# A change to a kernel

A Trainium2 kernel in raw Bass for eight cores. Each change is traced through the code before it is run; then its result is given, and at the end why.

## The inputs

From the reference program:

~~~python
D_MODEL = 1024
BATCH = 8
SEQ = 2048
DEPTH = 1
D_CONF = D_MODEL // 2
D_SC = D_MODEL // 2
GROUP = 128
CONF_KERNEL = 31
SC_KERNEL = 3
N_BRANCH = 2
D_FF = int(math.ceil(8 * D_MODEL / 3 / 256) * 256)
D_IN = 2 * D_CONF + 3 * D_SC + N_BRANCH * D_MODEL
RMS_EPS = 1e-6
LN_EPS = 1e-5
kernel_name = "hybrid_conformer_shortconv_gated_adaln_block"
def setup_inputs(seed: int = 0) -> dict:
    key = jax.random.key(seed)
    ks = jax.random.split(key, 24)
    L, D = DEPTH, D_MODEL
    n = lambda k, shape, s: (jax.random.normal(k, shape, jnp.float32) * s)
    return {
        "x": n(ks[0], (BATCH, SEQ, D), 1.0),
        "c": n(ks[1], (BATCH, D), 1.0),
        "w_ada": n(ks[2], (L, D, 6 * D), 0.3 * D ** -0.5),
        "b_ada": n(ks[3], (L, 6 * D), 0.02),
        "norm1_g": 1.0 + n(ks[4], (L, D), 0.02),
        "w_in": n(ks[5], (L, D, D_IN), D ** -0.5),
        "b_glu": n(ks[6], (L, 2 * D_CONF), 0.02),
        "conf_dw_w": n(ks[7], (L, CONF_KERNEL, D_CONF), CONF_KERNEL ** -0.5),
        "conf_dw_b": n(ks[8], (L, D_CONF), 0.02),
        "conf_ln_g": 1.0 + n(ks[9], (L, D_CONF), 0.02),
        "conf_ln_b": n(ks[10], (L, D_CONF), 0.02),
        "conf_w_out": n(ks[11], (L, D_CONF, D), D_CONF ** -0.5),
        "conf_b_out": n(ks[12], (L, D), 0.02),
        "sc_dw_w": n(ks[13], (L, SC_KERNEL, D_SC), SC_KERNEL ** -0.5),
        "sc_w_out": n(ks[14], (L, D_SC, D), D_SC ** -0.5),
        "b_gate": n(ks[15], (L, N_BRANCH * D), 0.02),
        "w_o": n(ks[16], (L, D, D), D ** -0.5),
        "norm2_g": 1.0 + n(ks[17], (L, D), 0.02),
        "w_gu": n(ks[18], (L, D, 2 * D_FF), D ** -0.5),
        "w_down": n(ks[19], (L, D_FF, D), D_FF ** -0.5),
        "final_g": 1.0 + n(ks[20], (D,), 0.02),
    }
~~~

## The kernel

This version passes the check below. Parts that the changes do not touch are left out, as marked.

~~~python
from contextlib import ExitStack
import numpy as np
import concourse.bass as bass
import concourse.mybir as mybir
from concourse.bass_utils import run_bass_kernel_spmd
F32 = mybir.dt.float32
BF16 = mybir.dt.bfloat16
ALU = mybir.AluOpType
AF = mybir.ActivationFunctionType
NCORES = 8
S = 2048
TU = 512
# ... lines 13 to 17 left out
NH = (512, 384)
NP = 11
TCUT = ((0, 6), (6, 9), (9, 10), (10, 11))
CHAIN = ((0, 1, 2, 3, 4, 5, 6, 7), (1, 0, 3, 2, 5, 4, 7, 6), (0, 1, 2, 3, 4, 5, 6, 7), (1, 0, 3, 2, 5, 4, 7, 6), (0, 1, 2, 3, 4, 5, 6, 7))
# ... lines 22 to 24 left out
O_XS, O_H, O_VEC, O_CST, O_MOD, O_GM, O_BP, M = 0, 65536, 98304, 99344, 100176, 100368, 100432, 100480
# ... lines 26 to 32 left out
O_CVP, O_GCS, O_ACC = M + 16384, M + 32896, M + 36992
O_MIX, O_GSB, O_GY = M + 16384, M + 57472, M + 105728
O_AB, O_SG, O_OT, O_OT3 = M + 16384, M + 81920, M + 102400, 0
O_N2, O_N2SQ, O_SUMB = M + 94208, M + 86016, M + 61440
O_HW = O_H + 10240
# ... lines 38 to 44 stand in the diff
NWR, NOT, NOTB = 4, 4, 6
class Book:
    def __init__(self):
        self.known, self.noted, self.count = {}, {}, {}
    def again(self):
# ... lines 50 to 54 left out
    def at(self, *key):
        return self.known[key] if self.known else ("mm", 0)
# ... lines 57 to 59 left out
    def wait_ge(self, sem, n):
        if self.had.get(sem, 0) < n:
            self.had[sem] = n
            self.e.wait_ge(self.sems[sem], n)
def _order():
# ... lines 65 to 67 left out
    def step():
        if pend:
            s.append(pend.pop(0))
    def flush():
        while pend:
# ... lines 73 to 75 left out
    def ln(r):
        pend.extend([("ln_a", r), ("ln_b", r)] + [("ln_s", j, r) for j in range(4)])
# ... lines 78 to 83 left out
    def sc(j, r, hook=()):
        s.append(("sc_g", j, r))
        s.extend(hook)
# ... lines 87 to 94 left out
    def bg_start():
        s.append(("bg_c",))
        for _ in range(NRING):
            bg_dma()
    def bg_step():
        if bg["dot"] < NBG:
# ... lines 101 to 103 left out
            if bg["dot"] == NBG:
                s.append(("bg_end",))
                s.extend([("xr", r) for r in range(2)])
# ... lines 107 to 165 left out
    def next_load():
        n = place["n"]
        if n < len(loads) - 4:
            s.append(("load",) + loads[n] + ("CDAB"[n % 4],))
        if n == len(loads) - 5:
            s.extend([("load",) + loads[n + 1 + i] + ("H%d" % i,) for i in range(4)])
        place["n"] += 1
    def gu(j, r):
        s.append(("gu", j, r))
    def wo(r, after):
# ... lines 176 to 181 left out
        for (i, (m, rr)) in enumerate(o):
            s.append(("wo", m, rr))
            if r > 0:
                s.extend([("pr2", q, r - 1) for q in ({0: (0,), 1: (1,), 2: (2, 3)} if r == 1 else {q: (q,) for q in range(4)}).get(i, ())])
            if rr == 3 and m in (3, 7):
                next_load()
# ... lines 188 to 190 left out
    def appliers(kind, r):
        left = [(kind, r, k) for k in range(KD)]
        def one():
            if left:
                s.append(left.pop(0))
        return left, one
    def pipeline(units, sq, st, ap):
# ... lines 198 to 200 left out
        s.extend([(st, 0), (sq, 1)])
        for r in range(2, NR):
            left, one = appliers(ap, r - 2)
            units(r, one)
            while left:
# ... lines 206 to 208 left out
            s.extend([(st, r - 1), (sq, r)])
    pipeline(wo, "sq2", "st2", "h2")
    def sums(h, q):
        return [("ss", h, q, i) for i in range(4)]
    def pairs(h, c):
        return [("tt", h, c, i) for i in range(4)]
    def group(h, q):
        s.append(("dga", h, q))
        if q < 3:
            s.extend(sums(h, q + 1))
        s.append(("dgb", h, q))
        s.extend([("sqf", 2 * h + 1, 2 * q + 1), ("sqf", 2 * h + 1, 2 * q), ("sqf", 2 * h, 2 * q), ("sqf", 2 * h, 2 * q + 1)])
    def ffn(h, rest):
        todo, gsum = [], []
        tsum = [("ht", h, x, i) for x in range(4) for i in range(2)]
        def tick(j, r):
            if j == 0 and h == 1:
                s.append(("stf", r - 2))
            elif rest:
                s.append(rest.pop(0))
                if h == 0 and j < 3 and s[-1][2] in (1, 2, 3, 4) and s[-1][1] == 2:
# ... lines 230 to 273 stand in the diff
    for q in range(4):
        group(0, q)
        next_load()
        next_load()
# ... lines 278 to 281 left out
    for m in range(KD):
        s.extend([("dt", m), ("sqf", 4, m)])
        if m < 2:
            s.append(("stf", 3 - m))
        elif m == 2:
            s.extend([("sm", 0), ("sm", 1)])
        else:
            s.append(("sm", m - 1))
        for _ in range(3 if m else 0):
            if rest:
                s.append(rest.pop(0))
    s.append(("sm", KD - 1))
    s.append(("stf", 4))
    s.extend([("out", 4, k) for k in range(KD)])
    return s
ORDER = _order()
SLOT_OF = {(t[1], t[2]): t[3] for t in ORDER if t[0] == "load"}
SLOT_OF.update({("w8", 0): "A", ("w8", 1): "B", ("w8", 2): "E"})
LOAD_AFTER = {
    ("w8", 3): [("ua", 1, 3)], ("w8", 4): [("ua", 3, 3)], ("w8", 5): [("sc_b", 2, 3)],
    ("w8", 6): [("sc_b", 3, 3)], ("w8", 7): [("gb", 1, 3)], ("w8", 8): [("gb", 3, 3)], ("w8", 9): [("gb", 5, 3)],
# ... lines 303 to 310 stand in the diff
    if _s[0] == "H":
        LOAD_AFTER[_k, _i] = [("gv", 21, 3)]
    else:
        _all = [t[1:] for t in ORDER if t[0] == "load" and t[3] == _s]
        LOAD_AFTER[_k, _i] = [LAST_USE[_all[_all.index((_k, _i, _s)) - 1][:2]]]
SC_SLOT = "EAB"
SC_W8 = (2, 3, 4)
SEMS = (
# ... lines 319 to 323 left out
    "zeroed", "csilu", "setup", "square_a", "square_d", "rstd", "xhat", "dot", "modul", "h_act", "h_dve", "h_pool",
    "sigm", "u_out", "stap", "conv_act", "conv_bf", "ln_act", "ln_dve", "s_out", "gcopy", "sc_dve", "sc_act",
    "d_sp0", "d_sp2", "d_sp3", "d_bk", "h_sum", "g_sum", "g_copy", "g_part", "d_back0", "d_back1", "t_out", "s_sum", "first_a", "part",
    "gate_sig", "gate_dve", "mix_out", "bg_silu", "bg_dve", "x_out", "norm_dve", "silu_g", "ff_out", "o_tile",
)
def emit(book):
# ... lines 330 to 336 left out
    w_d = {"w8": din("w8", [22, 128, 4096]), "w4": din("w4", [2, 128, 4096]), "wd": din("wd", [8, 128, 2816])}
    w_d.update({"w8b": w_d["w8"], "wdb": w_d["wd"]})
# ... lines 339 to 342 left out
    with ExitStack() as st:
# ... lines 344 to 358 left out
        mod, gm, bp1 = f32ap(O_MOD, 48), f32ap(O_GM, 16), f32ap(O_BP, 8)
# ... lines 360 to 376 left out
        rstdn, tmpn = ring32(O_N2, 2), ring32(O_N2 + 4096, 2)
# ... lines 378 to 380 left out
        tsum = [[bfap(o, NP * NH[h]).rearrange("p (j t) -> p j t", t=NH[h]) for o in O_T[h]] for h in range(2)]
        wsum = [[[bfap(o, NP * 128) for o in b] for b in O_S4[h]] for h in range(2)]
        htile = [[bfap(o + x * 4096, 4 * TU) for x in range(4)] for o in O_GT]
        gtile = [[[bfap(o + b * 4096 + i * 1024, 512) for i in range(4)] for b in range(2)] for o in O_GS]
        gm1, gu2, gy2, gc22 = ring32(O_GX, 4)
# ... lines 386 to 389 left out
        sg, otile = ring32(O_SG, 2), ring32(O_OT, NOT)
# ... lines 391 to 393 left out
        def hk(k, r):
            return hbuf[:, ((r // 2) * KD + k) * 2 * TU + (r % 2) * TU:((r // 2) * KD + k) * 2 * TU + (r % 2 + 1) * TU]
        def xk(k, r):
            if r > 1:
                return xhalf[:, k, (r - 2) * TU:(r - 1) * TU]
            return xs[:, (r * KD + k) * TU:(r * KD + k + 1) * TU]
        def xf(k, f):
            c0, n = PIECES[f]
            return xk(k, f) if f < 2 else xhalf[:, k, c0 - 2 * TU:c0 - 2 * TU + n]
# ... lines 403 to 406 left out
        def ff(j, r):
# ... lines 408 to 411 left out
            return hbuf[:, (h * KD + kh * 4) * 2 * TU:(h * KD + kh * 4 + 4) * 2 * TU].rearrange("p (k t) -> p k t", t=2 * TU)[
                :, :, nh * TU:(nh + 1) * TU]
        def gkey(h, j):
            return ("w8", "w8b")[h], 11 + j // 2
# ... lines 416 to 421 stand in the diff
            return slot[SLOT_OF[("wd", "wdb")[h], m]][:, kh * NP * 128:(kh + 1) * NP * 128]
        at = book.at
        def sig_of(sem, *keys):
            book.note(sem, 1, keys)
            return sems[sem], 1
# ... lines 427 to 432 left out
        def _(e):
# ... lines 434 to 448 left out
            def group(out, pairs, *keys):
                n = len(pairs)
                for i, (lt, rh) in enumerate(pairs):
# ... lines 452 to 456 left out
            def w8(s, blk, r):
                return [(slot[s][:, kt * 512 + blk * 128: kt * 512 + (blk + 1) * 128], hk(kt, r)) for kt in range(KD)]
            def w8_half(s, blk, r):
                c = (blk // 2) * 2048 + (blk % 2) * 128
                return [(slot[s][:, c + kt * 256:c + kt * 256 + 128], hk(kt, r)) for kt in range(KD)]
# ... lines 462 to 467 left out
            def stream(k, r):
                w.wait_ge(*at("h1", r, k))
                w.wait_ge(*at("w8h", 0, k // 4))
                for blk in range(4):
# ... lines 472 to 474 left out
                    mm = e.matmul(out, lhsT=lt, rhs=hk(k, r), start=(k == 0), stop=(k == KD - 1))
# ... lines 476 to 528 left out
            def sc_part(kind, q, j, r):
                n = j * 3 + q
                w.wait_ge(*at("w8", SC_W8[n // 4]))
                wait_h(r)
                group(next_bank((kind, j, r)), w8(SC_SLOT[n // 4], n % 4, r), (kind, j, r))
            def gate(m, r):
                i = 5 + m // 2
                s, blk = SLOT_OF["w8", i], (m % 2) * 2
                w.wait_ge(*at("w8", i))
                wait_h(r)
                group(next_bank(("ga", m, r)), w8(s, blk, r), ("ga", m, r))
# ... lines 540 to 545 left out
                group(next_bank(("gb", m, r)), w8(s, blk + 1, r), ("gb", m, r))
# ... lines 547 to 552 left out
            def wo(m, r):
                out = next_bank(("wo", m, r))
                w.wait_ge(*at("w8", 9 + m // 4))
# ... lines 556 to 569 left out
            def gu(j, r):
                key = ("w8" if r < 2 else "w8b", 11 + j // 2)
                s, blk = SLOT_OF[key], (j % 2) * 2
                w.wait_ge(*at(*key))
                wait_h(r, "h2")
                group(gu_bank(("gg", j, r), 13), w8(s, blk, r), ("gg", j, r))
                clock["t"] += 8
                group(gu_bank(("gv", j, r), 15), w8(s, blk + 1, r), ("gv", j, r))
                clock["t"] += 8
            def quarter(h, j, i, out, lhs, rhs, start=True):
                for p in range(4):
                    mm = e.matmul(out, lhsT=lhs[:, p, :], rhs=rhs[:, p, :], start=(start and p == 0), stop=(p == 3),
                                  skip_group_check=not start)
                clock["t"] += 4
                mm.then_inc(*done(("gm", h, j, i)))
            def wait_sums(h, j, i, x):
                w.wait_ge(*at("gs", h, j, i))
# ... lines 587 to 593 stand in the diff
                quarter(h, j, 0, gu_bank(("gA", h, j), 60), gpart(h, j, 0, 0), hpart(h, 0, 0))
                out = gu_bank(("gB", h, j), 11)
# ... lines 596 to 602 stand in the diff
                out = gu_bank(("gC", h, j), 38)
# ... lines 604 to 610 stand in the diff
                w.wait_ge(*at("gm1", h, j))
                quarter(h, j, 5, bank[in_bank["gA", h, j]], gpart(h, j, 0, 1), hpart(h, 1, 0), False)
            def seven_d(h, j):
                for part in range(2):
                    w.wait_ge(*at("ht", h, 3, part))
                w.wait_ge(*at("gc22", h, j))
                quarter(h, j, 6, bank[in_bank["gC", h, j]], gpart(h, j, 1, 1), as4(htile[h][3], TU), False)
# ... lines 618 to 631 left out
            def pair_a(h, q):
                s1, s2, s3, s4 = wsum[h][q % 2]
                t1, t2, t3 = tsum[h]
# ... lines 635 to 637 left out
                for j in range(20):
                    for nh in range(2):
                        w.wait_ge(*at("ff", j, 2 * h + nh))
                w.wait_ge(*at("ff", 20, 2 * h))
                w.wait_ge(*at("ff", 20, 2 * h + 1))
# ... lines 643 to 645 left out
                product(h, q, 1, out, s2, t2, True, 2)
                product(h, q, 2, pair_bank(("dd", h, q)), s1, t1, True, 0)
                out = pair_bank(("dc", h, q))
                w.wait_ge(*at("ss", h, q, 3))
                product(h, q, 3, out, s3, t3, True, 1)
            def pair_b(h, q):
                s4 = wsum[h][q % 2][3]
                w.wait_ge(*at("u2", h, q))
                w.wait_ge(*at("ff", 21, 2 * h + 1))
                product(h, q, 4, bank[in_bank["db", h, q]], s4, fpair(h, 1, 1, 0, NP), True)
# ... lines 656 to 659 left out
            def down(m):
                out = next_bank(("dt", m))
                w.wait_ge(*at("wdb", m))
                group(out[:, 0:256], [(wpart(1, m, kh)[:, p * 128:(p + 1) * 128], ff(2 * p + kh, 3)[:, 256:512])
# ... lines 664 to 722 left out
        def _(e):
# ... lines 724 to 731 left out
            def rstd1(r):
# ... lines 733 to 736 left out
                e.activation(out=rs1[r % 2], in_=psum("st1", r), func=AF.Ln, bias=vcol(C_EPSR)).then_inc(
                    *sig_of("rstd", ("lnv1", r), ("freed", "st1", r)))
                w.wait_ge(*at("lnv1", r))
                e.activation(out=rs1[r % 2], in_=rs1[r % 2], func=AF.Exp, scale=-0.5).then_inc(*sig_of("rstd", ("rs1", r)))
            def h1_tile(k, r):
# ... lines 742 to 744 left out
                e.activation(out=hk(k, r), in_=xstk(k, r), func=AF.Identity, bias=mod[:, k:k + 1], scale=gm[:, k:k + 1]).then_inc(
                    *sig_of("h_act", ("h1", r, k)))
            def gains(k):
                w.wait_ge(*at("gb1"))
                w.wait_ge(*at("dot_sc", k))
                e.activation(out=gm[:, k:k + 1], in_=mod[:, 8 + k:9 + k], func=AF.Identity, bias=gb1[:, k:k + 1]).then_inc(
                    *sig_of("modul", ("gm1", k)))
                w.wait_ge(*at("dot_sh", k))
                e.activation(out=mod[:, k:k + 1], in_=mod[:, k:k + 1], func=AF.Identity, bias=vcol(C_BADA + k)).then_inc(
# ... lines 754 to 772 left out
            def glu(j, r):
# ... lines 774 to 779 left out
                e.activation(out=sig[i], in_=psum("ub", j, r), func=AF.Sigmoid, bias=vcol(C_BGLU + 4 + j)).then_inc(
                    *sig_of("sigm", ("sig", j, r), ("freed", "ub", j, r)))
            def conv(j, r):
# ... lines 783 to 788 left out
                e.activation(out=c32[:, j * TU:(j + 1) * TU], in_=psum("cv", j, r), func=AF.Identity, bias=vcol(C_DWB + j)).then_inc(
                    *sig_of("conv_act", ("c32", j, r)))
                e.activation(out=csq[:, j * TU:(j + 1) * TU], in_=psum("cv", j, r), func=AF.Square, bias=vcol(C_DWB + j)).then_inc(
                    *sig_of("conv_act", ("csq", j, r), ("freed", "cv", j, r)))
            def ln_a(r):
# ... lines 794 to 796 left out
                e.activation(out=mean_sb, in_=psum("mu", r), func=AF.Identity).then_inc(
                    *sig_of("ln_act", ("mean", r), ("freed", "mu", r)))
            def ln_b(r):
                w.wait_ge(*at("var", r))
                e.activation(out=sqv2, in_=sqv2, func=AF.Ln, bias=vcol(C_EPSL)).then_inc(*sig_of("ln_act", ("lnv", r)))
# ... lines 802 to 804 left out
                e.activation(out=rstd2, in_=sqv2, func=AF.Exp, scale=-0.5).then_inc(*sig_of("ln_act", ("rstd2", r)))
            def ln_s(j, r):
# ... lines 807 to 810 left out
                e.activation(out=tile(sbuf_s, j, r), in_=t1[j % 2], func=AF.Silu, bias=vcol(C_LNB + j), scale=vcol(C_LNG + j)).then_inc(
                    *sig_of("s_out", ("s", j, r)))
            def sc_g(j, r):
# ... lines 814 to 822 left out
                e.activation(out=gcs[i], in_=psum("sc_g", j, r), func=AF.Identity).then_inc(
                    *sig_of("gcopy", ("gcs", j, r), ("freed", "sc_g", j, r)))
            def sc_v(j, r):
# ... lines 826 to 830 left out
                e.activation(out=acc[i], in_=cvp[j % 2][:, r * TU + 2: r * TU + 2 + TU], func=AF.Identity,
                             scale=vcol(C_SCW + j * 3 + 2)).then_inc(*sig_of("sc_act", ("acc0", j, r)))
# ... lines 833 to 835 left out
            def gate(m, r):
# ... lines 837 to 842 left out
                e.activation(out=gsb[0], in_=psum("ga", m, r), func=AF.Sigmoid, bias=vcol(C_BGATE + m)).then_inc(
                    *sig_of("gate_sig", ("sga", m, r), ("freed", "ga", m, r)))
                w.wait_ge(*at("mm_gb", m, r))
                if n > 0:
                    w.wait_ge(*at("mix", (n - 1) // NR, (n - 1) % NR))
                e.activation(out=gsb[1], in_=psum("gb", m, r), func=AF.Sigmoid, bias=vcol(C_BGATE + 8 + m)).then_inc(
                    *sig_of("gate_sig", ("sgb", m, r), ("freed", "gb", m, r)))
            def squares(name, x_key, mm_old, r):
                for k in range(KD):
# ... lines 852 to 854 left out
                    e.activation(out=sq2[k], in_=xk(k, r), func=AF.Square).then_inc(*sig_of("square_a", (name, r, k)))
            def rstd_n(name, r, old):
                w.wait_ge(*at("mm_" + name, r))
                if old:
                    w.wait_ge(*at(*old))
                e.activation(out=rstdn[r % 2], in_=psum(name, r), func=AF.Ln, bias=vcol(C_EPSR)).then_inc(
                    *sig_of("rstd", ("lnv" + name, r), ("freed", name, r)))
# ... lines 862 to 873 stand in the diff
                w.wait_ge(*at("mm_gg", j, r))
                if i in old_ff:
                    w.wait_ge(*at("ff", *old_ff[i]))
                old_ff[i] = (j, r)
                if r == 2 and j == 0:
                    w.wait_ge(*at("xdn", 7, 0))
                e.activation(out=sg[i], in_=psum("gg", j, r), func=AF.Silu).then_inc(
# ... lines 881 to 888 stand in the diff
            def seven_silu(h, j):
                for nh, src in ((0, psum("gA", h, j)), (1, gy2)):
                    r = 2 * h + nh
                    i = n_gu["i"] % 2
                    n_gu["i"] += 1
                    w.wait_ge(*(at("c12", h, j) if nh else at("mm_gm", h, j, 5)))
                    if i in old_ff:
                        w.wait_ge(*at("ff", *old_ff[i]))
                    old_ff[i] = (j, r)
                    e.activation(out=sg[i], in_=src, func=AF.Silu).then_inc(
                        *sig_of("silu_g", ("sg", j, r), *([] if nh else [("freed", "gA", h, j)])))
            def pair_copy(h, q):
                w.wait_ge(*at("mm_dg", h, q, 0))
                w.wait_ge(*(at("u2", h, q - 1) if q else at("mod2")))
                e.activation(out=m1t[h], in_=psum("da", h, q)[:, 0:NH[h]], func=AF.Identity).then_inc(*sig_of("first_a", ("m1", h, q)))
            def square_f(f, k):
# ... lines 905 to 923 left out
                if f == 4:
                    w.wait_ge(*at("sqf", f, k))
                    e.activation(out=xf(k, f), in_=xf(k, f), func=AF.Identity, scale=vcol(C_GF + k)).then_inc(*sig_of("gained", ("xg", k)))
            def rstd_f(f):
                n = PIECES[f][1]
                to = rstdn[f % 2][:, 0:n]
# ... lines 930 to 932 left out
                else:
                    w.wait_ge(*at("xn", f + 2, 7))
                e.activation(out=to, in_=psum("stf", f)[:, 0:n], func=AF.Ln, bias=vcol(C_EPSR)).then_inc(
                    *sig_of("rstd", ("lnvstf", f), ("freed", "stf", f)))
                w.wait_ge(*at("lnvstf", f))
                e.activation(out=to, in_=to, func=AF.Exp, scale=-0.5).then_inc(*sig_of("rstd", ("rsstf", f)))
# ... lines 939 to 943 left out
            for t in ORDER:
# ... lines 945 to 995 left out
        def _(e):
# ... lines 997 to 999 left out
            def sq1_tile(k, r):
# ... lines 1001 to 1003 left out
                e.tensor_tensor(out=sq1[r // 2][k], in0=xstk(k, r), in1=xstk(k, r), op=ALU.mult).then_inc(*sig_of("square_d", ("sq1", r, k)))
            def dot_pair(k):
# ... lines 1006 to 1011 left out
                e.scalar_tensor_tensor(out=junk[1], in0=wada[i][:, 1024:2048], scalar=vcol(C_G1 + k), in1=cact, op0=ALU.mult, op1=ALU.mult,
                                       accum_out=mod[:, 8 + k:9 + k]).then_inc(*sig_of("dot", ("dot_sc", k)))
                w.wait_ge(*at("wada", k, 0))
                e.scalar_tensor_tensor(out=junk[0], in0=wada[i][:, 0:1024], scalar=1.0, in1=cact, op0=ALU.mult, op1=ALU.mult,
                                       accum_out=mod[:, k:k + 1]).then_inc(*sig_of("dot", ("dot_sh", k)))
            def xhat(k, r):
# ... lines 1018 to 1020 left out
                e.tensor_tensor(out=xstk(k, r), in0=xstk(k, r), in1=rs1[r % 2], op=ALU.mult).then_inc(*sig_of("xhat", ("xhat", r, k)))
            def h1_tile(k, r):
# ... lines 1023 to 1025 left out
                e.tensor_scalar(out=hk(k, r), in0=xstk(k, r), scalar1=gm[:, k:k + 1], scalar2=mod[:, k:k + 1],
                                op0=ALU.mult, op1=ALU.add).then_inc(*sig_of("h_dve", ("h1", r, k)))
            def build_stap():
# ... lines 1029 to 1033 left out
                e.tensor_tensor(out=o3, in0=i3, in1=w3, op=ALU.mult).then_inc(*sig_of("stap", ("stap",)))
            def opening():
                e.memset(mod, 0.0).then_inc(*sig_of("setup", ("mod0",)))
                w.wait_ge(*at("vecs"))
                e.tensor_scalar(out=bp1, in0=vecs[:, C_BADA + 8:C_BADA + 16], scalar1=1.0, scalar2=None, op0=ALU.add).then_inc(
                    *sig_of("setup", ("bp1",)))
                w.wait_ge(*at("bp1"))
                e.tensor_tensor(out=gb1, in0=bp1, in1=vecs[:, C_G1:C_G1 + 8], op=ALU.mult).then_inc(*sig_of("setup", ("gb1",)))
# ... lines 1042 to 1054 left out
            def glu(j, r):
# ... lines 1056 to 1059 left out
                e.scalar_tensor_tensor(out=upad[:, j * UW + 32 + r * TU: j * UW + 32 + (r + 1) * TU], in0=psum("ua", j, r),
                                       scalar=vcol(C_BGLU + j), in1=sig[i], op0=ALU.add, op1=ALU.mult).then_inc(
                    *sig_of("u_out", ("u", j, r), ("freed", "ua", j, r)))
            def conv(j, r):
# ... lines 1064 to 1071 left out
                e.tensor_tensor(out=cbf[:, i * TU:(i + 1) * TU], in0=c32[:, (j - 1) * TU:j * TU], in1=c32[:, j * TU:(j + 1) * TU],
                                op=ALU.add).then_inc(*sig_of("conv_bf", ("cbf", i, r)))
                w.wait_ge(*at("csq", j, r))
                lo = csq[:, (j - 1) * TU:j * TU]
                e.tensor_tensor(out=lo, in0=lo, in1=csq[:, j * TU:(j + 1) * TU], op=ALU.add).then_inc(*sig_of("conv_bf", ("csq2", i, r)))
            def pair_sq2(i, r):
                w.wait_ge(*at("sq2", r, 2 * i + 1))
                e.tensor_tensor(out=sq2[2 * i], in0=sq2[2 * i], in1=sq2[2 * i + 1], op=ALU.add).then_inc(*sig_of("square_d", ("pr2", i, r)))
            def ln_a(r):
# ... lines 1081 to 1083 left out
                e.scalar_tensor_tensor(out=sqv2, in0=mean_sb, scalar=-1.0, in1=mean_sb, op0=ALU.mult, op1=ALU.mult).then_inc(
# ... lines 1085 to 1087 left out
                e.tensor_tensor(out=sqv2, in0=psum("m2", r), in1=sqv2, op=ALU.add).then_inc(
                    *sig_of("ln_dve", ("var", r), ("freed", "m2", r)))
            def ln_s(j, r):
# ... lines 1091 to 1099 left out
                e.tensor_tensor(out=t1[i], in0=t1[i], in1=rstd2, op=ALU.mult).then_inc(*sig_of("ln_dve", ("t1b", j, r)))
            def sc_v(j, r):
# ... lines 1102 to 1112 left out
                e.tensor_tensor(out=cv[:, 2 + r * TU: 2 + (r + 1) * TU], in0=psum("sc_v", j, r), in1=gcs[i], op=ALU.mult).then_inc(
                    *sig_of("sc_dve", ("cv_in", j, r), ("freed", "sc_v", j, r)))
            def sc_b(j, r):
# ... lines 1116 to 1118 left out
                e.scalar_tensor_tensor(out=acc[i], in0=cv[:, r * TU + 1: r * TU + 1 + TU], scalar=vcol(C_SCW + j * 3 + 1), in1=acc[i],
                                       op0=ALU.mult, op1=ALU.add).then_inc(*sig_of("sc_dve", ("acc1", j, r)))
                w.wait_ge(*at("acc1", j, r))
                e.scalar_tensor_tensor(out=acc[i], in0=cv[:, r * TU: r * TU + TU], scalar=vcol(C_SCW + j * 3), in1=acc[i],
                                       op0=ALU.mult, op1=ALU.add).then_inc(*sig_of("sc_dve", ("acc2", j, r)))
                w.wait_ge(*at("acc2", j, r))
                w.wait_ge(*at("mm_sc_b", j, r))
                e.tensor_tensor(out=tile(vbuf, j, r), in0=psum("sc_b", j, r), in1=acc[i], op=ALU.mult).then_inc(
                    *sig_of("sc_dve", ("v", j, r), ("freed", "sc_b", j, r)))
            def bg_dot(c):
# ... lines 1129 to 1133 left out
                e.scalar_tensor_tensor(out=junkG, in0=ringG[i], scalar=1.0, in1=cactG, op0=ALU.mult, op1=ALU.mult,
                                       accum_out=mod[:, 16 + c:17 + c]).then_inc(*sig_of("bg_dve", ("bg_dot", c)))
            def bg_end():
                w.wait_ge(*at("bg_dot", NBG - 1))
                e.tensor_tensor(out=mod[:, 16:48], in0=mod[:, 16:48], in1=vecs[:, C_BADA + 16:C_BADA + 48], op=ALU.add).then_inc(
                    *sig_of("bg_dve", ("mod2",)))
                w.wait_ge(*at("mod2"))
                e.scalar_tensor_tensor(out=gm[:, 8:16], in0=mod[:, 32:40], scalar=1.0, in1=vecs[:, C_G2:C_G2 + 8],
                                       op0=ALU.add, op1=ALU.mult).then_inc(*sig_of("bg_dve", ("gm2",)))
            def gate(m, r):
# ... lines 1144 to 1149 left out
                e.scalar_tensor_tensor(out=gy[i], in0=psum("gco", m, r), scalar=vcol(C_CBO + m), in1=gsb[0], op0=ALU.add, op1=ALU.mult).then_inc(
# ... lines 1151 to 1153 left out
                e.tensor_tensor(out=gsb[1], in0=psum("gsc", m, r), in1=gsb[1], op=ALU.mult).then_inc(
# ... lines 1155 to 1158 left out
                e.tensor_tensor(out=tile(mixed, m, r), in0=gsb[1], in1=gy[i], op=ALU.add).then_inc(*sig_of("mix_out", ("mix", m, r)))
            def wo(m, r):
                w.wait_ge(*at("mm_wo", m, r))
                w.wait_ge(*at("xr", r))
                w.wait_ge(*at("mod2"))
                e.scalar_tensor_tensor(out=xk(m, r), in0=psum("wo", m, r), scalar=mod[:, 16 + m:17 + m], in1=xk(m, r),
                                       op0=ALU.mult, op1=ALU.add).then_inc(*sig_of("x_out", ("xwo", m, r), ("freed", "wo", m, r)))
# ... lines 1166 to 1186 stand in the diff
                w.wait_ge(*at("mm_gv", j, r))
                w.wait_ge(*at("sg", j, r))
                w.wait_ge(*(at("mm_dg", 0, 3, 6) if r > 1 else at("mm_wo", 7, 3)))
                e.tensor_tensor(out=ff(j, r), in0=psum("gv", j, r), in1=sg[i], op=ALU.mult).then_inc(
                    *sig_of("ff_out", ("ff", j, r), ("freed", "gv", j, r)))
            def h_sum(h, x, i):
                b11, b12, b21, b22 = [hpart(h, kh, nh)[:, 2 * i:2 * i + 2, :] for kh in range(2) for nh in range(2)]
                t1, t2, t3, t4 = [as4(t, TU)[:, 2 * i:2 * i + 2, :] for t in htile[h]]
                for r in (2 * h, 2 * h + 1):
                    for k in range(KD):
                        w.wait_ge(*at("h2", r, k))
# ... lines 1198 to 1204 left out
                    w.wait_ge(*at("ht", h, 0, i))
                    e.tensor_tensor(out=t2, in0=b22, in1=t1, op=ALU.subtract).then_inc(*sig_of("h_sum", ("ht", h, 1, i)))
                elif x == 2:
                    e.tensor_tensor(out=t3, in0=b22, in1=b12, op=ALU.subtract).then_inc(*sig_of("h_sum", ("ht", h, 2, i)))
                else:
# ... lines 1210 to 1220 stand in the diff
                    e.tensor_tensor(out=s1, in0=a21, in1=a22, op=ALU.add).then_inc(*sig_of("g_sum", ("gs", h, j, 0)))
                elif i == 1:
                    w.wait_ge(*at("gs", h, j, 0))
                    e.tensor_tensor(out=s2, in0=s1, in1=a11, op=ALU.subtract).then_inc(*sig_of("g_sum", ("gs", h, j, 1)))
                elif i == 2:
                    w.wait_ge(*at("gs", h, j, 1))
                    e.tensor_tensor(out=s4, in0=a12, in1=s2, op=ALU.subtract).then_inc(*sig_of("g_sum", ("gs", h, j, 2)))
                else:
                    e.tensor_tensor(out=s3, in0=a11, in1=a21, op=ALU.subtract).then_inc(*sig_of("g_sum", ("gs", h, j, 3)))
# ... lines 1230 to 1244 stand in the diff
                w.wait_ge(*at("mm_gm", h, j, 3))
                e.tensor_tensor(out=gc22, in0=psum("gC", h, j), in1=gy2, op=ALU.add).then_inc(*sig_of("g_part", ("gc22", h, j)))
            def seven_c(h, j):
                w.wait_ge(*at("gc22", h, j))
                w.wait_ge(*at("mm_gm", h, j, 4))
                e.tensor_tensor(out=gy2, in0=psum("gE", h, j), in1=gy2, op=ALU.add).then_inc(
                    *sig_of("g_part", ("c12", h, j), ("freed", "gE", h, j)))
            def seven_d(h, j):
                w.wait_ge(*at("mm_gm", h, j, 6))
                e.tensor_tensor(out=gu2, in0=psum("gC", h, j), in1=gu2, op=ALU.add).then_inc(
                    *sig_of("g_part", ("c21", h, j), ("freed", "gC", h, j)))
                for nh, val in ((1, gc22), (0, gu2)):
# ... lines 1257 to 1259 left out
                    w.wait_ge(*at("sg", j, r))
                    w.wait_ge(*(at("mm_dg", 0, 3, 6) if h else at("mm_wo", 7, 3)))
                    e.tensor_tensor(out=ff(j, r), in0=val, in1=sg[i], op=ALU.mult).then_inc(*sig_of("ff_out", ("ff", j, r)))
                n_gu["i"] += 2
            def pair_sum(h, c, i):
                p0, p1 = TCUT[c]
                b11, b12, b21, b22 = [fpair(h, kh, nh, p0, p1) for kh in range(2) for nh in range(2)]
                t1, t2, t3 = [t[:, p0:p1, :] for t in tsum[h]]
                for j in range(2 * p0, 2 * p1):
                    for r in (2 * h, 2 * h + 1):
                        if i or j % 2 == 0:
                            w.wait_ge(*at("ff", j, r))
# ... lines 1272 to 1286 left out
            def weight_sum(h, q, i):
                s1, s2, s3, s4 = wsum[h][q % 2]
# ... lines 1289 to 1292 left out
                    w.wait_ge(*at("mm_dg", h, q - 2, 6))
                elif q == 1 and h == 0:
                    w.wait_ge(*at("mm_gv", 21, 1))
                elif q == 1:
# ... lines 1297 to 1308 stand in the diff
                elif i == 1:
                    w.wait_ge(*at("ss", h, q, 0))
                    e.tensor_tensor(out=s2, in0=s1, in1=a11, op=ALU.subtract).then_inc(*sig_of("s_sum", ("ss", h, q, 1)))
                elif i == 2:
                    w.wait_ge(*at("ss", h, q, 1))
                    e.tensor_tensor(out=s4, in0=a12, in1=s2, op=ALU.subtract).then_inc(*sig_of("s_sum", ("ss", h, q, 2)))
                else:
                    e.tensor_tensor(out=s3, in0=a11, in1=a21, op=ALU.subtract).then_inc(*sig_of("s_sum", ("ss", h, q, 3)))
            def gained_add(src, m, f, *keys):
                x = xf(m, f)
                e.scalar_tensor_tensor(out=x, in0=src, scalar=mod[:, 40 + m:41 + m], in1=x, op0=ALU.mult, op1=ALU.add).then_inc(*sig_of("part", *keys))
            def pair_a(h, q):
# ... lines 1321 to 1323 left out
                if h == 0:
                    for r in (0, 1):
                        w.wait_ge(*at("xn", r, m + 1))
                else:
                    w.wait_ge(*at("back", 0))
                    w.wait_ge(*at("back", 1))
# ... lines 1330 to 1334 left out
                else:
                    w.wait_ge(*at("ff", 21, 2 * h + 1))
                e.tensor_tensor(out=u2, in0=psum("db", h, q)[:, 0:n], in1=m1t[h], op=ALU.add).then_inc(*sig_of("part", ("u2", h, q)))
                w.wait_ge(*at("u2", h, q))
                w.wait_ge(*at("mm_dg", h, q, 2))
                e.tensor_tensor(out=y, in0=psum("dd", h, q)[:, 0:n], in1=u2, op=ALU.add).then_inc(
# ... lines 1341 to 1347 left out
            def pair_b(h, q):
                n = NH[h]
                m, f = 2 * q, 2 * h
                if h == 0:
                    w.wait_ge(*at("back0"))
# ... lines 1353 to 1363 left out
            def add(f, k):
                n = PIECES[f][1]
                at_k = CHAIN[f].index(k)
                i = n_sq["i"] % 2
                n_sq["i"] += 1
                before = CHAIN[f][at_k - 1]
                w.wait_ge(*at("sqf", f, k))
                w.wait_ge(*(at("added", f, before) if at_k > 1 else at("sqf", f, before)))
                if at_k < KD - 1:
                    e.tensor_tensor(out=total[f % 2][:, 0:n], in0=total[f % 2][:, 0:n], in1=sqx[i][:, 0:n], op=ALU.add).then_inc(
                        *sig_of("added", ("added", f, k)))
                else:
                    w.wait_ge(*(at("mm_stf", f - 2) if f > 1 else at("mm_wo", 7, 3)))
                    e.tensor_tensor(out=totalb[f % 2][:, 0:n], in0=total[f % 2][:, 0:n], in1=sqx[i][:, 0:n], op=ALU.add).then_inc(
                        *sig_of("added", ("added", f, k), ("total", f)))
            def final(f, k):
                n = PIECES[f][1]
                w.wait_ge(*at("rsstf", f))
                if f == 4:
                    w.wait_ge(*at("xg", k))
                    e.tensor_tensor(out=otile3[:, k * 256:(k + 1) * 256], in0=xf(k, 4), in1=rstdn[0][:, 0:256], op=ALU.mult).then_inc(
# ... lines 1385 to 1394 left out
                e.scalar_tensor_tensor(out=dst[:, 0:n], in0=xf(k, f), scalar=vcol(C_GF + k), in1=rstdn[f % 2][:, 0:n],
                                       op0=ALU.mult, op1=ALU.mult).then_inc(*sig_of("o_tile", ("ot", f, k)))
# ... lines 1397 to 1461 left out
        def _(e):
# ... lines 1463 to 1497 left out
            def h1_tile(k, r):
                w.wait_ge(*at("xhat", r, k))
                e.tensor_scalar(out=hk(k, r), in0=xstk(k, r), scalar1=gm[:, k:k + 1], scalar2=mod[:, k:k + 1],
                                op0=ALU.mult, op1=ALU.add).then_inc(*sig_of("h_pool", ("h1", r, k)))
            def final(k):
                w.wait_ge(*at("rsstf", 4))
                w.wait_ge(*at("xg", k))
                e.tensor_tensor(out=otile3[:, k * 256:(k + 1) * 256], in0=xf(k, 4), in1=rstdn[0][:, 0:256], op=ALU.mult).then_inc(
# ... lines 1506 to 1533 left out
        def _(e):
# ... lines 1535 to 1547 left out
            def opening():
# ... lines 1549 to 1558 left out
                w.wait_ge(*at("w8", 2))
# ... lines 1560 to 1596 left out
            def spill(r):
                w.wait_ge(*at("xn", r, 7))
                if r == 0:
                    e.dma_start(out=xsp0_d, in_=xs[:, 0:KD * TU]).then_inc(*landed("d_sp0", ("spill", 0)))
                    return
                dst = xsp_d.rearrange("p (k t) -> p k t", k=KD)[:, :, (r - 2) * TU:(r - 1) * TU]
# ... lines 1603 to 1613 stand in the diff
                n = 4 * 2 * TU
                e.dma_start(out=xs[:, KD * 2 * TU + i * n:KD * 2 * TU + (i + 1) * n], in_=xsp_d[:, i * n:(i + 1) * n]).then_inc(
                    *landed("d_back%d" % i, ("back", i)))
            def store(f, k):
# ... lines 1618 to 1628 left out
            for t in ORDER:
# ... lines 1630 to 1642 left out
                elif kind == "back0":
                    back_first()
                elif kind == "back":
                    back(*a)
# ... lines 1647 to 1670 left out
def _prep(x, c, w_ada, b_ada, norm1_g, w_in, b_glu, conf_dw_w, conf_dw_b, conf_ln_g, conf_ln_b, conf_w_out,
# ... lines 1672 to 1700 left out
    sb = lambda j: 1024 + 128 * j
# ... lines 1702 to 1719 left out
    w8 = np.stack(units, axis=0)
# ... lines 1721 to 1739 left out
~~~

## The check

Each version is built for the chip and then run in the instruction-level simulator with its race detector on. The run must end, and the outputs must be finite and agree with the reference within bounds. A version can fail by a data race, a semaphore race, a deadlock, NaN or inf, wrong values, a read of memory that it has not written, or a refusal by the build. The simulator fills memory that was never written with NaN and refuses most reads of bytes that still belong to an earlier tile.

## Change 1, to the kernel above

~~~diff
--- before.py
+++ after.py
@@ -38,7 +38,9 @@
 O_T = ((32768, 44032, 55296), (0, 8448, 16896))
 O_S4 = (((O_OT, O_OT + 2816, O_OT + 5632, O_N2 + 4096), (O_H + 1024, O_H + 3840, O_H + 6656, O_H + 9472)),
         ((O_H, O_H + 2816, O_H + 5632, O_N2 + 4096), (O_OT, O_OT + 2816, O_OT + 5632, 25344)))
-SQ = ((3, 4, 5, 6, 7, 8, 9), (2, 3, 4, 5, 6, 7, 8, 9))
+GROUPS = (((0,), (1,), (2,), (3,), (4, 5, 6), (7, 8), (9, 10, 11), (12, 13), (14, 15, 16), (17, 18), (19,), (20,), (21,)),
+          ((0,), (1,), (2, 3, 4), (5, 6, 7), (8, 9, 10), (11, 12, 13), (14, 15, 16), (17, 18, 19), (20,), (21,)))
+SEQ = tuple([j for g in gs for j in g[:-1]] for gs in GROUPS)
 O_GT, O_GS, O_GX = (0, 32768), (O_OT, O_H), O_N2SQ
 O_M1, O_U2, O_Y = (O_H + 12288, O_H + 8448), O_SG, O_SG + 2048
 NBG, NRING = 32, 6
@@ -230,44 +232,63 @@
                     s.append(("pr2", s[-1][2] - 1, 3))
                 if s[-1][0] == "h2" and s[-1][2] == 7:
                     s.append(("spill", s[-1][1]))
-            if tsum:
-                s.append(tsum.pop(0))
-            if gsum:
-                s.append(gsum.pop(0))
+            for _ in range(1 + h):
+                if tsum:
+                    s.append(tsum.pop(0))
+            for _ in range(2):
+                if gsum:
+                    s.append(gsum.pop(0))
             for _ in range(1 if j < 20 else 2):
                 if todo:
                     s.append(todo.pop(0))
-        for q in range(11):
-            j = 2 * q
-            if j in (12, 18, 20):
-                todo.extend(pairs(h, {12: 0, 18: 1, 20: 2}[j]))
-            if h == 1 and q == 5:
+        r0, r1 = 2 * h, 2 * h + 1
+        finished, cuts, unit = set(), [12, 18, 20], {"q": 0}
+        def finish(j):
+            finished.add(j)
+            if cuts and all(x in finished for x in range(cuts[0])):
+                todo.extend(pairs(h, {12: 0, 18: 1, 20: 2}[cuts.pop(0)]))
+            if j == 18:
+                todo.extend(sums(h, 0))
+            if j == SEQ[h][-1]:
+                s.append(("back", 0) if h == 1 else ("back0",))
+            while {2 * unit["q"], 2 * unit["q"] + 1} <= finished:
+                unit["q"] += 1
+                next_load()
+        for n, g in enumerate(GROUPS[h]):
+            if h == 1 and g[0] == 11:
                 s.append(("back", 1))
-            if q == SQ[h][-1] + 1:
-                s.append(("back", 0) if h == 1 else ("back0",))
-            if q + 1 in SQ[h]:
-                gsum.extend([("gs", h, j + 2, i) for i in range(4)])
-            r0, r1 = 2 * h, 2 * h + 1
-            if q in SQ[h]:
+            js, jp = g[:-1], g[-1]
+            for i, j in enumerate(js):
+                at_j = SEQ[h].index(j)
+                if at_j + 1 < len(SEQ[h]):
+                    gsum.extend([("gs", h, SEQ[h][at_j + 1], x) for x in range(4)])
                 s.append(("sa", h, j))
-                tick(j, r0)
-                gu(j + 1, r0)
-                tick(j, r1)
-                s.append(("sb", h, j))
-                tick(j + 1, r0)
-                gu(j + 1, r1)
-                tick(j + 1, r1)
+                if len(js) == 1:
+                    tick(j, r0)
+                    gu(jp, r0)
+                    tick(j, r1)
+                    s.append(("sb", h, j))
+                    tick(jp, r0)
+                    gu(jp, r1)
+                    tick(jp, r1)
+                else:
+                    s.append(("sb", h, j))
+                    tick(j, r0)
+                    gu(jp, (r0, r1)[i])
+                    tick(j, r1)
                 s.extend([("sc", h, j), ("sd", h, j)])
-            else:
-                for jj in (j, j + 1):
-                    if jj == 19:
-                        todo.extend(sums(h, 0))
-                    for r in (r0, r1):
-                        gu(jj, r)
-                        tick(jj, r)
-            if j == 18 and q in SQ[h]:
-                todo.extend(sums(h, 0))
-            next_load()
+                if len(js) == 2:
+                    tick(jp, (r0, r1)[i])
+                finish(j)
+            if not js:
+                if n + 1 < len(GROUPS[h]) and SEQ[h] and GROUPS[h][n + 1][0] == SEQ[h][0]:
+                    gsum.extend([("gs", h, SEQ[h][0], x) for x in range(4)])
+                for r in (r0, r1):
+                    gu(jp, r)
+                    tick(jp, r)
+            finish(jp)
+        s.extend(gsum)
+        gsum.clear()
         assert not rest and not gsum and not tsum
         s.extend(todo + pairs(h, 3))
     ffn(0, [("h2", 2, k) for k in range(KD)] + [("st2", 3)] + [("h2", 3, k) for k in range(KD)])
@@ -303,8 +324,12 @@
     ("w8", 10): [("gb", 7, 3)], ("w8", 11): [("ga", 7, 3), ("gsc", 7, 3)], ("w8", 12): [("ga", 7, 3), ("gsc", 7, 3)],
     ("w8", 13): [("wo", 3, 3)], ("w8", 14): [("wo", 7, 3)],
 }
-_uses = [(("w8" + sfx, 11 + q), ("gv", 2 * q + 1, r)) for q in range(11) for sfx, r in (("", 1), ("b", 3))]
-_uses = [(w, ("gm", r // 2, 2 * (w[1] - 11), 6) if w[1] - 11 in SQ[r // 2] else (n, j, r)) for w, (n, j, r) in _uses]
+_uses = []
+for _t in ORDER:
+    if _t[0] == "gu":
+        _uses.append(((("w8", "w8b")[_t[2] // 2], 11 + _t[1] // 2), ("gv",) + _t[1:]))
+    elif _t[0] == "sd":
+        _uses.append(((("w8", "w8b")[_t[1]], 11 + _t[2] // 2), ("gm",) + _t[1:] + (6,)))
 LAST_USE = dict(_uses + [(("wd", m), ("dg", 0, m // 2, 6)) for m in range(KD)])
 _fl = [t[1:] for t in ORDER if t[0] == "load" and (t[1], t[2]) not in LOAD_AFTER and t[1] in ("w8", "wd", "w8b", "wdb")]
 for _k, _i, _s in _fl:
@@ -416,6 +441,8 @@
         def gpart(h, j, mh, kh):
             b = (j % 2) * 2 + mh
             return slot[SLOT_OF[gkey(h, j)]].rearrange("p (k c) -> p k c", c=512)[:, kh * 4:kh * 4 + 4, b * 128:(b + 1) * 128]
+        def before(h, j, n=1):
+            return SEQ[h][SEQ[h].index(j) - n]
         def as4(tile4, n):
             return tile4.rearrange("p (k c) -> p k c", c=n)
         def wpart(h, m, kh):
@@ -587,7 +614,7 @@
                 for part in range(2):
                     w.wait_ge(*at("ht", h, x, part))
             def seven_a(h, j):
-                s1, s2, s3, s4 = [as4(t, 128) for t in gtile[h][(j // 2) % 2]]
+                s1, s2, s3, s4 = [as4(t, 128) for t in gtile[h][SEQ[h].index(j) % 2]]
                 w.wait_ge(*at(*gkey(h, j)))
                 wait_h(2 * h, "h2")
                 wait_h(2 * h + 1, "h2")
@@ -596,7 +623,7 @@
                 wait_sums(h, j, 1, 1)
                 quarter(h, j, 1, out, s2, as4(htile[h][1], TU))
             def seven_b(h, j):
-                s1, s2, s3, s4 = [as4(t, 128) for t in gtile[h][(j // 2) % 2]]
+                s1, s2, s3, s4 = [as4(t, 128) for t in gtile[h][SEQ[h].index(j) % 2]]
                 out = gu_bank(("gD", h, j), 14)
                 wait_sums(h, j, 0, 0)
                 quarter(h, j, 2, out, s1, as4(htile[h][0], TU))
@@ -604,7 +631,7 @@
                 wait_sums(h, j, 3, 2)
                 quarter(h, j, 3, out, s3, as4(htile[h][2], TU))
             def seven_c(h, j):
-                s4 = as4(gtile[h][(j // 2) % 2][3], 128)
+                s4 = as4(gtile[h][SEQ[h].index(j) % 2][3], 128)
                 out = gu_bank(("gE", h, j), 14)
                 w.wait_ge(*at("gs", h, j, 2))
                 quarter(h, j, 4, out, s4, hpart(h, 1, 1))
@@ -862,12 +889,11 @@
                 w.wait_ge(*at("lnv" + name, r))
                 e.activation(out=rstdn[r % 2], in_=rstdn[r % 2], func=AF.Exp, scale=-0.5).then_inc(*sig_of("rstd", ("rs" + name, r)))
             def h2(r, k):
-                if k % 2 == 0:
-                    w.wait_ge(*at("tmp", r, k))
-                    w.wait_ge(*at("gm2"))
-                    w.wait_ge(*at("mm_gb", 7, r))
-                    e.activation(out=hk(k, r), in_=tmpn[0], func=AF.Identity, bias=mod[:, 24 + k:25 + k], scale=gm[:, 8 + k:9 + k]).then_inc(
-                        *sig_of("h_act", ("h2", r, k)))
+                w.wait_ge(*at("tmp", r, k))
+                w.wait_ge(*at("gm2"))
+                w.wait_ge(*at("mm_gb", 7, r))
+                e.activation(out=hk(k, r), in_=tmpn[k % 2], func=AF.Identity, bias=mod[:, 24 + k:25 + k], scale=gm[:, 8 + k:9 + k]).then_inc(
+                    *sig_of("h_act", ("h2", r, k)))
             def gu(j, r):
                 i = n_gu["i"] % 2
                 n_gu["i"] += 1
@@ -881,8 +907,8 @@
                     *sig_of("silu_g", ("sg", j, r), ("freed", "gg", j, r)))
             def seven_copy(h, j):
                 w.wait_ge(*at("mm_gm", h, j, 0))
-                if j // 2 > SQ[h][0]:
-                    w.wait_ge(*at("gu2", h, j - 2))
+                if j != SEQ[h][0]:
+                    w.wait_ge(*at("gu2", h, before(h, j)))
                 elif h == 0:
                     w.wait_ge(*at("mm_st2", 3))
                 e.activation(out=gm1, in_=psum("gA", h, j), func=AF.Identity).then_inc(*sig_of("g_copy", ("gm1", h, j)))
@@ -1166,21 +1192,10 @@
             def h2(r, k):
                 w.wait_ge(*at("rsst2", r))
                 w.wait_ge(*at("xwo", k, r))
-                if k % 2 == 1:
-                    w.wait_ge(*at("gm2"))
-                    if k > 1 or r > 0:
-                        w.wait_ge(*at("h2", r if k > 1 else r - 1, k - 2 if k > 1 else 7))
-                    e.scalar_tensor_tensor(out=tmpn[1], in0=xk(k, r), scalar=gm[:, 8 + k:9 + k], in1=rstdn[r % 2],
-                                           op0=ALU.mult, op1=ALU.mult).then_inc(*sig_of("norm_dve", ("tmp", r, k), ("xn", r, k)))
-                    w.wait_ge(*at("tmp", r, k))
-                    w.wait_ge(*at("mm_gb", 7, r))
-                    e.tensor_scalar(out=hk(k, r), in0=tmpn[1], scalar1=mod[:, 24 + k:25 + k], scalar2=None, op0=ALU.add).then_inc(
-                        *sig_of("h_dve", ("h2", r, k)))
-                else:
-                    if k > 1 or r > 0:
-                        w.wait_ge(*at("h2", r if k > 1 else r - 1, k - 2 if k > 1 else 6))
-                    e.tensor_tensor(out=tmpn[0], in0=xk(k, r), in1=rstdn[r % 2], op=ALU.mult).then_inc(
-                        *sig_of("norm_dve", ("tmp", r, k), ("xn", r, k)))
+                if k > 1 or r > 0:
+                    w.wait_ge(*at("h2", r if k > 1 else r - 1, k - 2 if k > 1 else 6 + k))
+                e.tensor_tensor(out=tmpn[k % 2], in0=xk(k, r), in1=rstdn[r % 2], op=ALU.mult).then_inc(
+                    *sig_of("norm_dve", ("tmp", r, k), ("xn", r, k)))
             def gu(j, r):
                 i = n_gu["i"] % 2
                 n_gu["i"] += 1
@@ -1210,11 +1225,11 @@
                     w.wait_ge(*at("ht", h, 1, i))
                     e.tensor_tensor(out=t4, in0=b21, in1=t2, op=ALU.subtract).then_inc(*sig_of("h_sum", ("ht", h, 3, i)))
             def g_sum(h, j, i):
-                s1, s2, s3, s4 = [as4(t, 128) for t in gtile[h][(j // 2) % 2]]
+                s1, s2, s3, s4 = [as4(t, 128) for t in gtile[h][SEQ[h].index(j) % 2]]
                 a11, a12, a21, a22 = [gpart(h, j, mh, kh) for mh in range(2) for kh in range(2)]
                 w.wait_ge(*at(*gkey(h, j)))
-                if j // 2 - 2 >= SQ[h][0]:
-                    w.wait_ge(*at("mm_gm", h, j - 4, 4))
+                if SEQ[h].index(j) > 1:
+                    w.wait_ge(*at("mm_gm", h, before(h, j, 2), 4))
                 elif h == 1:
                     w.wait_ge(*at("mm_dg", 0, 3, 6))
                 if i == 0:
@@ -1230,15 +1245,15 @@
             def seven_a(h, j):
                 w.wait_ge(*at("gm1", h, j))
                 w.wait_ge(*at("mm_gm", h, j, 1))
-                if j // 2 > SQ[h][0]:
-                    w.wait_ge(*at("ff", j - 2, 2 * h))
+                if j != SEQ[h][0]:
+                    w.wait_ge(*at("ff", before(h, j), 2 * h))
                 e.tensor_tensor(out=gu2, in0=psum("gB", h, j), in1=gm1, op=ALU.add).then_inc(
                     *sig_of("g_part", ("gu2", h, j), ("freed", "gB", h, j)))
             def seven_b(h, j):
                 w.wait_ge(*at("gu2", h, j))
                 w.wait_ge(*at("mm_gm", h, j, 2))
-                if j // 2 > SQ[h][0]:
-                    w.wait_ge(*at("sg", j - 2, 2 * h + 1))
+                if j != SEQ[h][0]:
+                    w.wait_ge(*at("sg", before(h, j), 2 * h + 1))
                 e.tensor_tensor(out=gy2, in0=psum("gD", h, j), in1=gu2, op=ALU.add).then_inc(
                     *sig_of("g_part", ("gy1", h, j), ("freed", "gD", h, j)))
                 w.wait_ge(*at("gy1", h, j))
@@ -1297,12 +1312,12 @@
                     for k in range(4, KD):
                         w.wait_ge(*at("stored", 1, k))
                 elif h == 0:
-                    w.wait_ge(*at("mm_gm", 0, 2 * SQ[0][-1], 6))
+                    w.wait_ge(*at("mm_gm", 0, SEQ[0][-1], 6))
                     w.wait_ge(*at("mod2"))
                     w.wait_ge(*at("h2", 3, 6))
                     w.wait_ge(*at("h2", 3, 7))
                 else:
-                    w.wait_ge(*at("mm_gm", 1, 2 * SQ[1][-1], 6))
+                    w.wait_ge(*at("mm_gm", 1, SEQ[1][-1], 6))
                     w.wait_ge(*at("mm_dg", 0, 3, 6))
                 if i == 0:
                     e.tensor_tensor(out=s1, in0=a21, in1=a22, op=ALU.add).then_inc(*sig_of("s_sum", ("ss", h, q, 0)))
@@ -1603,11 +1618,11 @@
                 e.dma_start(out=dst, in_=xhalf[:, :, (r - 2) * TU:(r - 1) * TU]).then_inc(*landed("d_sp%d" % r, ("spill", r)))
             def back_first():
                 w.wait_ge(*at("spill", 0))
-                w.wait_ge(*at("mm_gm", 0, 2 * SQ[0][-1], 6))
+                w.wait_ge(*at("mm_gm", 0, SEQ[0][-1], 6))
                 e.dma_start(out=xs[:, 0:KD * TU], in_=xsp0_d).then_inc(*landed("d_bk", ("back0",)))
             def back(i):
                 if i == 0:
-                    w.wait_ge(*at("mm_gm", 1, 2 * SQ[1][-1], 6))
+                    w.wait_ge(*at("mm_gm", 1, SEQ[1][-1], 6))
                 w.wait_ge(*at("spill", 2))
                 w.wait_ge(*at("spill", 3))
                 w.wait_ge(*at("mm_dg", 0, 3, 6))
~~~

### Trace

1. The hunks, in order.
 - `SQ` becomes `GROUPS` and `SEQ`. Units that take the seven-product form may now be odd-numbered and sit two to a triple.
 - `ffn`: new order of `sa/sb/sc/sd/gu/tick`, of `gs`, `ht`, `pairs`, `sums`, `back`, `back0` and `next_load`.
 - `_uses`/`LAST_USE`: the gate on slot reloads is taken from `ORDER`.
 - `before`, and the `gtile` parity, become `SEQ[h].index(j)`.
 - `h2`: ACT now does every k; DVE only writes `tmpn[k % 2]`.
 - `seven_copy`, `seven_a`, `seven_b` and `g_sum` get predecessors from `SEQ`; `weight_sum`, `back_first` and `back` get the last element of `SEQ`.

2. The lists. `SEQ[0]` = 4,5,7,9,10,12,14,15,17. `SEQ[1]` = 2,3,5,6,8,9,11,12,14,15,17,18. Each is a list, so `.index` works. Every j from 0 to 21 occurs once per half. Ticks for h=0: seven singles give 14, three triples 18, three pairs 12, in all 44, as in the old loop.

3. Are the `ht` sums issued before their first use? h=0 has four singles, 8 ticks with one pop each, so all 8 `ht` come before `("sa",0,4)`. h=1 has two singles, 4 ticks with `1 + h` = 2 pops, again 8 before `("sa",1,2)`. Both counts are exact.

4. Are the `gs` sums issued before their `sa`? DVE's `seven_a` waits on `mm_gm 1`, which needs `gs 1`, so a late `gs` would block DVE on itself. First one: group `(3,)` extends `gsum`, and two ticks pop 4. In a triple, three ticks lie between one `sa` and the next, up to 6 pops for 4 items. A pair has four ticks. Nothing remains for `s.extend(gsum)`.

5. `gtile` reuse: 4→0, 5→1, 7→0, 9→1. `g_sum(0,7)` waits `mm_gm(0,4,4)`, product 4 being the last to read a `gtile` (s4). It is issued while j=5 is worked on, after `sc 4`, so the wait can be met. The last one, 17 (index 8), waits on 14's product. For h=1 indices 0 and 1 wait `mm_dg 0 3 6`. The parity is the same in PE's three functions and in `g_sum`.

6. A change of order at `("sa",0,4)`: `rest` is eight `h2(2,k)` and then `("st2",3)`. The eight ticks before it pop only the `h2`, so `st2 3` falls in `tick(4, r0)`, after `sa` and `sb`. ACT's `seven_copy(0,4)` waits `mm_st2 3`. Is that a cycle? PE in `sa` and `sb` needs the unit's weights, `gs 0,1,3`, `ht 0,1,2`, h2 of r=0,1 and four banks; no printed line there waits on `gm1` or `gu2`. PE therefore reaches `st2 3`. Its inputs, `pr2 0..3` for r=3, are appended at h2 k=1..4, when j is 0, 1 or 2 (`j < 3` holds), before `sa`. ACT's squares of r=3 end the pipeline, earlier still.

7. The remaining link is `st2 3`'s bank. Were it one held by gA, gB, gD or gC, its release would need ACT or DVE to get past `seven_copy`, and that would be a deadlock. Those are the four newest; the others were last held by earlier tuples, and ACT and DVE free them in tuples before `sa 4`. By the printed holds, relative to `sa 4` at 0, the gg/gv estimates end at 7 or earlier and gB's at 15. An oldest-first choice is safe. The allocator's body is left out.

8. Is `("st2",3)` itself safe in `tick`? `s[-1][2]` on a 2-tuple would fail, but `j < 3` is false at j=4 and is tested first.

9. Holds in a triple: gA at 0, gB at 4, gD at 8, gC at 12, gg at 16, gv at 24, gE at 32. Products 5 and 6 end at 40 and 44. gA's estimate is 60 and gC's is 12+38=50, both past their last product, so neither looks free while PE still has to accumulate into it. Pairs keep the old order.

10. Scratch. `gm1` is rewritten after `gu2(before)`, its reader. `gu2` waits `ff(before, 2h)`, the last multiply of `seven_d`. `gy2` waits `sg(before, 2h+1)`, ACT's last read. `gc22` is written after `gu2`, so after its DVE reader's successor has completed. PE accumulates into gA only after `wait_ge(*at("gm1", h, j))`. In the first half the scratch shares `O_N2SQ` with the squares in `sq2`; `mm_st2 3` guards that.

11. The `sg` ring. ACT counts one per `gu` and two per `seven_silu`; DVE one per `gu`, then `+= 2` in `seven_d`. In a triple no `gu` lies between `sc` and `sd`, so parities agree: gu6r0, 4/n0, 4/n1, gu6r1, 5/n0, 5/n1. `old_ff` guards each overwrite.

12. `h2`. DVE's wait before `tmpn[k%2]` is the read two earlier: k=2 waits h2 k=0; k=0 and 1 of r>0 wait r-1's 6 and 7 (`6 + k`). Removed from DVE: `gm2` and `mm_gb 7 r`; ACT now has both for all k. At r=0, k=1 has no `h2` wait, but `rsst2` follows `xwo`, which waits `mod2`, after every background dot. The value is the same, gm·x·rstd + shift, and fp32 per-partition scale and bias are legal on ACT. `weight_sum`'s waits on h2 3 6 and 3 7 still name the last readers of `tmpn`.

13. Reloads. `_uses` runs in `ORDER`, later entries replacing earlier ones. Unit 3 (j=6,7) ends at `gm(0,7,6)`, after both gv of 6. Unit 8 (16,17) ends at `gm(0,17,6)`. TensorE matmuls complete in program order, as the Trainium skill's TensorE page states, so the last entry covers earlier ones; DVE's `gs` reads of the slot precede product 6 through products 1 to 4. `next_load` goes unit by unit; in a triple at most the next unit is needed early, inside the four-slot ring.

14. Tail. `sums(h,0)` come at finish(18), after `sd 17` or `sd 18`; `weight_sum` waits on product 6 of `SEQ[h][-1]`. Cut 12 fires once 0..11 are finished, and `pair_sum` waits each `ff`. `back0` (bytes 0-16383) waits `gm(0,17,6)`, the last reader of `htile[0]`; `back 0` (from 32768) waits `gm(1,18,6)`. `back 1` (49152 up) misses `htile[1]`, which ends at 49152.

15. Weighing. No printed line gives a race, a stale read or a wrong value. The riskiest change is `sa 4` ahead of `st2 3`; PE's `seven_a`/`seven_b`, which have no wait on `gm1`, close it, subject to the unseen bank choice. If that choice took a held bank, a deadlock would come first. The forecast is a pass.

Verdict before the run: it passes the check (chance of passing: 77 in 100).

### Result

The version passed the check.

## Why change 1 passed

A near version deadlocked:

~~~text
DeadlockException: Deadlock detected!
simulate(): machine quiescent with 5 timeline(s) still parked — deadlock:
  Core 0: PE waits for DVE, DVE waits for PE.
  Core 0: PE is stuck at I-3972 (EventSemaphore, just before kernel.py:607): s_h_sum (Sem187) is 12 and must be >= 13. DVE I-8013 (TensorTensor, kernel.py:1222) would add 1, but comes 3 instructions after I-8010, where DVE is stuck; 3 more instructions would add to it.
  Core 0: DVE is stuck at I-8010 (EventSemaphore, just before kernel.py:1260): s_mm (Sem100) is 430 and must be >= 431. PE I-3977 (Matmult, kernel.py:607) would add 1, but comes 5 instructions after I-3972, where PE is stuck; 151 more instructions would add to it.
[cut]
~~~

From that version to this one:

~~~diff
--- before.py
+++ after.py
@@ -233,6 +233,7 @@
                 if s[-1][0] == "h2" and s[-1][2] == 7:
                     s.append(("spill", s[-1][1]))
-            if tsum:
-                s.append(tsum.pop(0))
+            for _ in range(1 + h):
+                if tsum:
+                    s.append(tsum.pop(0))
             for _ in range(2):
                 if gsum:
~~~

The near version broke at the start of the second half. `GROUPS[1]` opens with two singles, `(0,)` and `(1,)`, before the triple `(2, 3, 4)`. That gives four ticks before `("sa",1,2)`, while `tsum` holds eight sums, six of which (x = 0, 1 and 2) PE's `seven_a` and `seven_b` need. A triple also issues `sa` and `sb` with no tick between them. `for _ in range(1 + h):` pops two per tick, so all eight are queued first. In the first half four singles give eight ticks, and one pop each is enough.

The near version popped one per tick. Its message fits. `s_h_sum` stands at 12, which is eight from h=0 plus four from h=1 (x = 0 and 1). PE needs 13, the first part of `("ht",1,2,·)`, which `wait_sums(h, j, 3, 2)` in `seven_b` demands. I-8013 and "3 more instructions" make up the four missing sums. DVE stands before them at I-8010, the wait on `mm_gm` 3 in its own `seven_b`: counted through the diffs, kernel.py:1260 is the write of `gc22` that follows that wait. I-3977 is five after PE's stop: the second part's wait and then four matmuls.

The rule comes from the code and the message: each engine issues in `ORDER`, so a sum queued behind a DVE wait that needs it never runs.

On a chip. No chip run of this version is shown, and a pass in the simulator leaves that open.

The trace in hindsight. The forecast was right. Step 3 decided it: "two singles, 4 ticks with `1 + h` = 2 pops, again 8" closes exactly the near version's deadlock, and the recount agrees. Step 15 nevertheless ranked `sa 4` ahead of `st2 3` as the riskiest spot, not the `ht` count, where one pop fewer per tick in the second half deadlocks; as it stands, each half queues all eight sums before its first `sa`, two more than `sa` and `sb` need. Steps 7 and 9 rest on the left-out body of `gu_bank`, and "oldest-first" is a guess. The pass settles in the simulator that no held bank blocked `st2 3`.

To carry over. When units are regrouped so that two stages of one unit become adjacent in a static issue order, recount how many producer instructions are queued on each engine before the first stage that waits for them, for each half separately.
